# A change to a kernel

A Trainium2 kernel in raw Bass. Each change is traced through the code before it is run; then its result is given, and at the end why.

## The inputs

From the reference program:

~~~python
D_MODEL = 1024
BATCH = 1
SEQ = 512
DEPTH = 1
EPS = 1e-6
CONV_WIDTH = D_MODEL
CONV_K = 3
GDN_HEADS = 8
GDN_DK = 128
GDN_DV = 128
GDN_CONV_K = 4
GDN_CHUNK = 64
GDN_QK = GDN_HEADS * GDN_DK
GDN_VW = GDN_HEADS * GDN_DV
D_FF = 256 * ((8 * D_MODEL // 3 + 255) // 256)
FFN_CONV_K = 3
IN_SPLITS = (CONV_WIDTH, CONV_WIDTH, CONV_WIDTH, GDN_QK, GDN_QK, GDN_VW, GDN_VW, GDN_HEADS, GDN_HEADS, D_MODEL, D_MODEL)
IN_WIDTH = sum(IN_SPLITS)
CHUNK = 64
HEAD_DIM = 64
POOL_WINDOWS = (2, 4, 8, 16)
POOL_WIDTH = D_MODEL // 4
POOL_GROUP = POOL_WIDTH // len(POOL_WINDOWS)
DSA_WIDTH = 3 * D_MODEL // 8
DSA_HEADS = DSA_WIDTH // HEAD_DIM
FOX_WIDTH = 3 * D_MODEL // 8
FOX_HEADS = FOX_WIDTH // HEAD_DIM
MIX_WIDTH = POOL_WIDTH + DSA_WIDTH + FOX_WIDTH
IDX_HEADS = 8
IDX_DIM = 32
DSA_TOPK_MAX = 256
DSA_QBLOCK = 32
FOX_QBLOCK = 128
RMS_EPS = 1e-6
IN_COLS = 2 * POOL_WIDTH + 4 * DSA_WIDTH + IDX_HEADS * IDX_DIM + IDX_DIM + IDX_HEADS + 4 * FOX_WIDTH + FOX_HEADS
def setup_inputs(seed=0):
    out = dict(first_inputs(seed))
    for name, value in second_inputs(seed + 1).items():
        if name != "x":
            out[name + "_2"] = value
    return out
def setup_inputs(seed=0):
    import zlib
    import numpy as np
    out = dict(_drawn_inputs(seed))
    spreads = {}
    factors = {'gdn_norm_g': 7.622, 'norm_ffn_g': 3.721, 'norm_g_2': 5.373, 'final_g_2': 2.808}
    for name, (base, spread) in spreads.items():
        noise = np.random.default_rng([zlib.crc32(name.encode()), seed]).standard_normal(out[name].shape)
        drawn = base * np.exp(spread * noise) if base else spread * noise
        out[name] = __import__('jax').numpy.asarray(drawn.astype(out[name].dtype))
    for name, factor in factors.items():
        out[name] = (out[name] * factor).astype(out[name].dtype)
    return out
~~~

## The kernel

This version passes the check below. Parts that the changes do not touch are left out, as marked.

~~~python
from contextlib import ExitStack
import concourse.bass as bass
from concourse import mybir
P = 128
F32 = mybir.dt.float32
F32R = mybir.dt.float32r
ALU = mybir.AluOpType
ACT = mybir.ActivationFunctionType
AX_X = mybir.AxisListType.X
ds = bass.ds
T = 512
TC = T // P
D = 1024
KD = D // P
HEADS = 8
FF = 2816
FB = FF // P
EPS = 1e-6
NEG = -1.0e30
A_BG, A_CG, A_XV, A_Q, A_K, A_V, A_Z = (i * D for i in range(7))
A_AB = 7 * D
A_GA = A_AB + 2 * HEADS
A_GB = A_GA + D
H_HI, H_LO = 0, KD
YA_HI, YA_LO = 2 * KD, 3 * KD
YB_HI, YB_LO = 4 * KD, 5 * KD
MIX_HI, MIX_LO = 2 * KD, 3 * KD
FF_CUT = (12, 10)
FF_HI, FF_LO = 2 * KD, 4 * KD
SLOTS_A = 4 * KD
C_G, C_NEGE, C_E, C_BETA, C_BKD, C_EL = (TC * i for i in range(6))
N_COL = 6 * TC
N_TAP = 3 * 4 + 3
R_MIX_G = 0
R_CONV_A = 8
R_CONV_G = 32
R_FFN_G = 128
R_CONV_F = 136
R_FIN_G = R_CONV_F + 3 * 2 * FB
R_G2 = R_FIN_G + 8
R_PSC = R_G2 + 8
R_GDN_G = R_PSC + 2
R_END = R_GDN_G + 1
PAR_DMAS = 13
HX = 6
GROUPS = HX
IDX_HEADS = 8
TOPK = 128
FILL, TAKEN = -3.0e38, -3.3e38
B_PV, B_PG, B_DQ, B_DK, B_DV, B_DG, B_IQ = 0, 256, 512, 896, 1280, 1664, 2048
B_IK, B_IW, B_FQ, B_FK, B_FV, B_FG, B_FF = 2304, 2336, 2344, 2728, 3112, 3496, 3880
B_END = B_FF + HX
SEL_AT = [P * c * (c + 1) // 2 for c in range(TC + 1)]
Z_UNITS = ([("iwff", 0, 0), ("ik", 0, B_IK), ("iq", 0, B_IQ), ("iq", 1, B_IQ + P)]
# ... lines 55 to 57 left out
W_ORDER = (5, 6, 7, 2, 3, 4, 0, 1)
MASKED = -3.0e38
def readers():
    n = {"act": 0, "dve": 0}
    out = []
    for what, _, _ in Z_UNITS:
        who = "dve" if what == "k" else "act"
        n[who] += 1
        out.append((who, n[who]))
    return out
Z_READER = readers()
def reads_of(what):
    return [count for (name, _, _), (_, count) in zip(Z_UNITS, Z_READER) if name == what]
Q_READ, V_READ, G_READ, PV_READ, PG_READ = (reads_of(w) for w in ("q", "v", "g", "pv", "pg"))
# ... lines 72 to 102 left out
    def __init__(self, eng, sem):
        self.eng, self.sem, self.base, self.n = eng, sem, 0, 0
    def link(self, ins):
        ins.then_inc(self.sem, 1)
        self.n += 1
        self.eng.wait_ge(self.sem, self.base + self.n)
    def enter(self, i, per):
        self.at, self.base, self.n, self.per = self.base + self.n, self.base + self.n + i * per, 0, per
    def leave(self, turns):
        assert self.n == self.per, (self.n, self.per)
        self.base, self.n = self.at + turns * self.per, 0
def hybrid_block_kernel(nc, x, norm_mix_g, w_in, conv_a_w, gdn_conv_w, gdn_A_log, gdn_dt_bias, gdn_norm_g,
                        w_a_out, w_b_out, w_o, norm_ffn_g, w_up, ffn_conv_w, w_down, norm_final_g,
                        w_in_2, norm_g_2, pool_w_2, pool_scale_2, fox_bf_2, w_out_2, final_g_2, out):
    with ExitStack() as ctx:
        def sb(name, shape, dt=F32):
            return ctx.enter_context(nc.sbuf_tensor(name, shape, dt))
        def sem(name):
            return ctx.enter_context(nc.semaphore(name))
# ... lines 122 to 134 left out
        Vt = sb("Vt", [P, TC, P])
        KT = sb("KT", [P, TC, P])
        QT = sb("QT", [P, TC, P])
        dec = sb("dec", [P, TC, P])
        LT = sb("LT", [P, TC, P])
        AT = sb("AT", [P, TC, P])
        Ti = sb("Ti", [P, TC, P])
        Ui = sb("Ui", [P, TC, P])
        Yb = sb("Yb", [P, TC, P])
        S = sb("S", [P, P])
        vn = sb("vn", [P, P])
        vd = sb("vd", [P, P])
        Rr = sb("Rr", [P, P])
        qs = sb("qs", [P, P])
        ident = sb("ident", [P, P])
        ones = sb("ones", [P, P])
        triu = sb("triu", [P, P])
        tril = sb("tril", [P, P])
        negT = sb("negT", [P, P])
        lev = sb("lev", [P, 7, P])
        negm1 = sb("negm1", [P, P])
        par = sb("par", [P, R_END])
        hcols = sb("hcols", [P, HEADS, N_COL])
        htaps = sb("htaps", [P, HEADS, N_TAP])
        hc = sb("hc", [P, N_COL])
# ... lines 160 to 162 left out
        ss = sb("ss", [P, 4, TC])
        rr = sb("rr", [P, 8, TC])
        mhalf = sb("mhalf", [P, 2 * TC])
        eps_one = sb("eps_one", [P, TC])
        eps_head = sb("eps_head", [P, TC])
        small = sb("small", [P, 80])
        guard = nc.sbuf_tensor("act_b", [P, 2 * KD, T], F32R)
        act_b = guard.__enter__()
        guard.__exit__(None, None, None)
        selb = sb("selb", [P, SEL_AT[TC]])
        pT = sb("pT", [P, TC, T])
        cbias = sb("cbias", [P, T])
        vraw = sb("vraw", [P, T])
        pw = sb("pw", [P, 2, P])
        gfin = sb("gfin", [P, D])
        frow = sb("frow", [HX, 2, T])
        wk = sb("wk", [P, D])
        outs = gate[:, 0:4, :].rearrange("p (c a) t -> p c (a t)", c=2)
        def slot(n):
            return act_a[:, n, :] if n < SLOTS_A else act_b[:, n - SLOTS_A, :]
        def flat(t):
            return t[:].rearrange("p c j -> p (c j)")
        def ring(g, what):
            return gate[:, 4 * (g % 2) + what, :]
# ... lines 187 to 196 left out
        gb = ctx.enter_context(nc.psum_tensor("gb", [P, 4, T], F32))
        gd = ctx.enter_context(nc.psum_tensor("gd", [P, 4, T], F32))
        xin = gate[:].rearrange("p (c a) t -> p c (a t)", c=TC)
        prow = Kt[:].rearrange("p c j -> p (c j)")
        def wide(ap):
            return ap.unsqueeze(2).to_broadcast([P, TC, P])
        def over(ap):
            return ap.unsqueeze(1).to_broadcast([P, TC, P])
        def bank(t):
            return t.rearrange("p (c j) -> p c j", c=TC)
        raw_landed = [sem(f"raw_landed{i}") for i in range(4)]
        hi_ready = sem("hi_ready")
# ... lines 209 to 264 left out
        u_ready = sem("u_ready")
        u_turned = sem("u_turned")
        t_first = sem("t_first")
        t_ready = sem("t_ready")
# ... lines 269 to 281 left out
        qs_ready = sem("qs_ready")
        o_ready = sem("o_ready")
        osq_ready = sem("osq_ready")
        oss_ready = sem("oss_ready")
        or_ready = sem("or_ready")
        on_ready = sem("on_ready")
        o_turned = sem("o_turned")
        yb_ready = sem("yb_ready")
        yb_hi = sem("yb_hi")
        yb_lo = sem("yb_lo")
# ... lines 292 to 341 left out
        def blocks(w):
            return w[0].rearrange("(k p) n -> p k n", p=P)
        w_in_v, w_a_v, w_b_v, w_o_v = blocks(w_in), blocks(w_a_out), blocks(w_b_out), blocks(w_o)
        w_up_v, w_dn_v = blocks(w_up), blocks(w_down)
        N_AB = 0
        N_B = 1
        N_C1 = N_B + 8 * HEADS
        N_C2 = N_C1 + KD
        N_D = N_C2 + 2 * KD
        N_UP = [N_D + KD, 0]
        N_DN = [N_UP[0] + 2 * FF_CUT[0], 0]
        N_UP[1] = N_DN[0] + 2 * KD
        N_DN[1] = N_UP[1] + 2 * FF_CUT[1]
        N_Z = N_DN[1] + 2 * KD
        N_W = N_Z + len(Z_UNITS)
        plan = schedule()
        R_C2 = KD
        R_D = R_C2 + KD
        R_UP = [R_D + KD, R_D + KD + FF_CUT[0] + KD]
        R_DN = [R_UP[0] + FF_CUT[0], R_UP[1] + FF_CUT[1]]
        B_COLS = (A_Q, A_K, A_V, A_CG, A_XV, A_BG, A_GA, A_Z)
# ... lines 363 to 365 left out
            def load(n, i, src, k=KD):
                if not isinstance(n, int) or n >= 4:
                    sp.wait_ge(split_ready, n - 3)
                dst = raw[:, i % 4, 0:k * P].rearrange("p (k n) -> p k n", k=k)
                sp.dma_start(dst, src).then_inc(raw_landed[i % 4], 16)
# ... lines 371 to 392 left out
            def column(less):
                return ds(sp.snap(past) + less, P)
            def head_loads(h):
                for s in range(8):
                    load(N_B + 8 * h + s, N_B + s, w_in_v[:, :, column(B_COLS[s] - 3 * P)])
                sp.reg_add(past, past, P)
# ... lines 399 to 461 left out
        def _(pe):
            def unit(n, i, b, k0, rhs_hi, rhs_lo, kn=KD, first=True, last=True, parts=1, ready=None):
                pe.wait_ge(split_ready, n + 1)
                todo = []
                for k in range(kn):
                    hi = whi[:, i % 2, k * P:k * P + P]
                    lo = wlo[:, i % 2, k * P:k * P + P]
                    a, c = slot(rhs_hi + k0 + k), slot(rhs_lo + k0 + k)
                    todo += [(hi, a), (hi, c), (lo, a)]
                each = len(todo) // parts
                for m, (l, r) in enumerate(todo):
                    if ready and m % 3 == 0:
                        pe.wait_ge(ready[0], ready[1] + m // 3 + 1)
                    ins = pe.matmul(gb[:, b, :], l, r, start=(first and m == 0), stop=(last and m == len(todo) - 1))
                    if m == len(todo) - 1:
                        ins.then_inc(unit_done, 1)
                    if (m + 1) % each == 0:
                        yield
            def whole(*a, **k):
                for _ in unit(*a, **k):
                    pass
            def norm_sum(n, ring, start, stop, bank=0):
                pe.wait_ge(xsq_ready, n + 1)
                pe.matmul(gd[:, bank, :], ones[:], (cx, ca)[ring][:], start=start, stop=stop).then_inc(xsq_used, 1)
            def norm_spread(norm, banks=(1,)):
                pe.wait_ge(xr_ready, norm + 1)
                for i, b in enumerate(banks):
                    for c in range(TC):
                        ins = pe.matmul(gd[:, b, c * P:c * P + P], rr[:, 4 + i, c:c + 1].to_broadcast([P, P]), ident[:],
                                        start=True, stop=True)
                ins.then_inc(xrb_ready, 1)
# ... lines 493 to 516 left out
            def step(g, h):
# ... lines 518 to 554 left out
                elif g == 6:
                    pe.wait_ge(u_ready, 7 * h + 1)
                    pe.wait_ge(lt_ready, 2 * h + 2)
                    for c in range(TC):
                        ins = pe.transpose(gd[:, 3, c * P:c * P + P], Ui[:, c, :], ident[:])
                    ins.then_inc(u_turned, 1)
                elif 7 <= g <= 18 and g % 2:
# ... lines 562 to 564 left out
                    else:
                        pe.wait_ge(t_ready, 5 * h + l)
                    for c in range(TC):
                        ins = pe.matmul(gd[:, 0, c * P:c * P + P], LT[:, c, :], Ti[:, c, :], start=True, stop=True)
                    ins.then_inc(y_done, 1)
                elif 7 <= g <= 18:
                    l = (g - 8) // 2
                    pe.wait_ge(ym_ready, 6 * h + l + 1)
                    if l == 0:
                        pe.wait_ge(vtok_ready, h + 1)
                    if l < 5:
                        for c in range(TC):
                            pe.matmul(gd[:, 1, c * P:c * P + P], Ui[:, c, :], Yb[:, c, :], start=True, stop=True)
                    for c in range(TC):
                        ins = pe.matmul(gd[:, 2, c * P:c * P + P], Yb[:, c, :], Ui[:, c, :], start=True, stop=True)
                    ins.then_inc(z_done, 1)
                elif 19 <= g <= 29:
                    c = (g - 18) // 3
                    what = (g - 18) % 3
                    if what == 0:
                        pe.wait_ge(s_ready, 3 * h + c)
                        pe.matmul(gd[:, 0, 0:P], KT[:, c, :], S[:], start=True, stop=True)
                        pe.matmul(gd[:, 0, P:2 * P], QT[:, c, :], S[:], start=True, stop=True).then_inc(ks_done, 1)
                    elif what == 1:
                        if c == 0:
                            pe.wait_ge(u_ready, 7 * h + 7)
                            rhs = Vt[:, 0, :]
                        else:
                            pe.wait_ge(rhs_ready, 3 * h + c)
                            rhs = Rr[:]
                        pe.matmul(gd[:, 3, 0:P], Ui[:, c, :], rhs, start=True, stop=True).then_inc(vn_done, 1)
                    else:
                        if c < TC - 1:
                            pe.wait_ge(vd_ready, 3 * h + c + 1)
                            pe.matmul(gd[:, 2, 0:P], Kt[:, c, :], vd[:], start=True, stop=True).then_inc(su_done, 1)
                        pe.wait_ge(vn_ready, 4 * h + c + 1)
                        if c >= 1:
                            pe.wait_ge(o_ready, 4 * h + c)
                        pe.matmul(gd[:, 1, 0:P], AT[:, c, :], vn[:], start=True, stop=True).then_inc(av_done, 1)
                elif g == 31:
                    pe.wait_ge(on_ready, h + 1)
                    for c in range(TC):
                        ins = pe.transpose(gd[:, 2, c * P:c * P + P], LT[:, c, :], ident[:])
                    ins.then_inc(o_turned, 1)
            def head(h, peeled):
                for s in range(8):
                    if peeled and s == 0:
                        pe.wait_ge(ab_g, 1)
                        pe.matmul(gd[:, 0, 0:HEADS * TC], triu[:], sm[:, 0, 0:HEADS * TC], start=True, stop=True)
                        pe.matmul(gd[:, 0, P:P + HEADS * TC], ones[:], sm[:, 0, 0:HEADS * TC],
                                  start=True, stop=True).then_inc(gcum_done, 1)
                        continue
                    if s >= 4:
                        free, count = ((conv_done, 3 * h + 1), (conv_done, 3 * h + 2), (conv_done, 3 * h + 3),
                                       (cg_copied, h + 1))[s - 4]
                        pe.wait_ge(free, count)
                    elif not peeled:
                        pe.wait_ge((cg_ready, ya_ready, ga_ready, z_ready)[s], h)
                    elif s == 3:
                        pe.wait_ge(ab_ready, 1)
                    u = unit(N_B + 8 * h + s, N_B + s, s % 4, 0, H_HI, H_LO, parts=4)
                    for m in range(4):
                        next(u)
                        if s >= 3:
                            step((s - 3) * 4 + m, h)
                        elif not peeled:
                            step(20 + s * 4 + m, h - 1)
                    for _ in u:
                        pass
            head(0, True)
            with pe.Fori(1, HEADS) as h:
                head(h, False)
            pe.wait_ge(ya_lo, HEADS)
            for j in range(KD):
                if j < 4:
                    pe.wait_ge((cg_ready, ya_ready, ga_ready, z_ready)[j], HEADS)
                else:
                    pe.wait_ge(out_read, j - 3)
                u = unit(N_C1 + j, N_C1 + j, j % 4, 0, YA_HI, YA_LO, parts=4)
                for m in range(4):
                    next(u)
                    if j < 3:
                        step(20 + j * 4 + m, HEADS - 1)
                for _ in u:
                    pass
            with pe.Fori(0, KD // 2) as i:
                for q in range(2):
                    pe.wait_ge(out_read, 2 * i + (R_C2 + q - 1))
                    whole(N_C2 + 4 * i + 2 * q, N_C2 + 2 * q, 2 * q, 0, H_HI, H_LO)
                    pe.wait_ge(yb_lo, HEADS)
                    whole(N_C2 + 4 * i + 2 * q + 1, N_C2 + 2 * q + 1, 2 * q + 1, 0, YB_HI, YB_LO)
            for j in range(KD):
                pe.wait_ge(out_read, R_D + (j - 3 if j >= 4 else -1 if j < 2 else 0))
                u = unit(N_D + j, N_D + j, j % 4, 0, MIX_HI, MIX_LO, parts=2, ready=(mix_lo, 0) if j == 0 else None)
                next(u)
# ... lines 660 to 665 left out
            def down(f, i, sums=False):
                kh = FF_CUT[f] // 2
                for q in range(2):
                    pe.wait_ge(out_read, 2 * i + (R_DN[f] + q - 1))
                    for s in range(2):
                        pe.wait_ge(up_lo, f * FF_CUT[0] + kh * (s + 1))
                        whole(N_DN[f] + 4 * i + 2 * q + s, N_DN[f] + 2 * q + s, q,
                              s * kh, FF_HI, FF_LO, kn=kh, first=(s == 0), last=(s == 1))
                        if sums and s == 0 and not (isinstance(i, int) and i == 0 and q == 0):
                            stream_sums(2 * i + q - 1)
            def stream_sums(j):
                peeled = isinstance(j, int)
                for i, b in ((0, 0), (1, 2)):
                    norm_sum(2 * j + (2 * KD + i), i, peeled and j == 0, peeled and j == KD - 1, b)
# ... lines 680 to 786 left out
            def place(c, half):
                b = 2 * c + half
                return gb[:, b, :] if b < 4 else gd[:, b - 4, :]
# ... lines 790 to 815 left out
        def _(sc):
            own = Steps(sc, act_order)
            def split(n, i, k=KD):
                sc.wait_ge(raw_landed[i % 4], (n + 4 - i % 4) * 4)
                if not isinstance(n, int) or n >= 2:
                    sc.wait_ge(unit_done, n - 1)
                sc.activation(whi[:, i % 2, 0:k * P], raw[:, i % 4, 0:k * P], ACT.Copy).then_inc(hi_ready, 1)
            def norm_square(n, ring, src, gain=1.0):
                if not isinstance(n, int) or n >= 2:
                    sc.wait_ge(xsq_used, n - 1)
                sc.activation((cx, ca)[ring][:], src, ACT.Square, scale=gain).then_inc(xsq_ready, 1)
            def norm_split(norm):
                for k in range(KD):
                    sc.wait_ge(hn_ready, KD * norm + k + 1)
                    sc.activation(act_a[:, H_HI + k, :], (qc, kc, vc)[k % 3][:], ACT.Copy).then_inc(hn_hi, 1)
# ... lines 831 to 849 left out
            def step(g, h):
                if g == 0:
                    for i, dst in ((0, Ti), (1, Ui)):
                        sc.wait_ge(kq_turned, 2 * h + 1 + i)
                        sc.activation(dst[:], bank(gd[:, i, :]), ACT.Square).then_inc(sq_ready, 1)
                elif g == 2:
                    sc.wait_ge(arg_ready, h + 1)
                    sc.activation(dec[:], dec[:], ACT.Exp).then_inc(dec_ready, 1)
                elif g == 3:
                    for i, dst in ((0, KT), (1, QT)):
                        sc.wait_ge(back_done, 2 * h + 1 + i)
                        sc.activation(dst[:], bank(gd[:, i, :]), ACT.Copy,
                                      scale=(1.0, float(P) ** -0.5)[i]).then_inc(kt_ready, 1)
                elif g == 5:
                    sc.wait_ge(v_turned, h + 1)
                    sc.activation(Vt[:], bank(gd[:, 1, :]), ACT.Copy).then_inc(vtok_ready, 1)
                elif g == 6:
                    sc.wait_ge(u_turned, h + 1)
                    sc.activation(Ti[:], bank(gd[:, 3, :]), ACT.Copy).then_inc(t_first, 1)
                elif 19 <= g <= 29:
                    c = (g - 18) // 3
                    what = (g - 18) % 3
                    if what == 0:
                        sc.wait_ge(rhs_ready, 3 * h + c)
                        sc.activation(qs[:], gd[:, 0, P:2 * P], ACT.Copy, scale=hc[:, C_E + c:C_E + c + 1]).then_inc(qs_ready, 1)
                    elif what == 1:
                        sc.wait_ge(vn_done, 4 * h + c + 1)
                        if c < TC - 1:
                            sc.activation(vd[:], gd[:, 3, 0:P], ACT.Copy,
                                          scale=hc[:, C_BKD + c:C_BKD + c + 1]).then_inc(vd_ready, 1)
                        sc.activation(vn[:], gd[:, 3, 0:P], ACT.Copy, scale=hc[:, C_BETA + c:C_BETA + c + 1]).then_inc(vn_ready, 1)
                elif g == 30:
                    sc.wait_ge(o_ready, 4 * h + 4)
                    sc.activation(Ti[:], LT[:], ACT.Square).then_inc(osq_ready, 1)
                elif g == 31:
                    sc.wait_ge(yb_ready, h + 1)
                    sc.activation(act_b[:, ds(h + (YB_HI - SLOTS_A), 1), :].rearrange("p a t -> p (a t)"),
                                  Yb[:].rearrange("p c j -> p (c j)"), ACT.Copy).then_inc(yb_hi, 1)
            def first_half(h, s):
                sc.wait_ge(unit_done, N_B + 8 * h + s + 1)
                if s < 3:
                    if s == 0:
                        sc.wait_ge(taps_ready, h + 1)
                    sc.activation((qc, kc, vc)[s][:], gb[:, s, :], ACT.Copy,
                                  scale=hw[:, 4 * s + 3:4 * s + 4]).then_inc(tap_first, 1)
                elif s == 3:
                    if not (isinstance(h, int) and h == 0):
                        sc.wait_ge(ya_lo, h)
                    sc.activation(cx[:], gb[:, 3, :], ACT.Copy).then_inc(cg_copied, 1)
                elif s == 6:
                    sc.activation(gate[:, ds(h, 1), :].rearrange("p a t -> p (a t)"), gb[:, 2, :], ACT.Tanh,
                                  scale=0.5).then_inc(ga_ready, 1)
                elif s == 7:
                    if not (isinstance(h, int) and h == 0):
                        sc.wait_ge(yb_ready, h)
                    sc.activation(zs[:], gb[:, 3, :], ACT.Silu).then_inc(z_ready, 1)
            def second_half(h, s):
                if s < 3:
                    sc.wait_ge(conv_done, 3 * h + s + 1)
                    dst = (qc, kc, vc)[s]
                    sc.activation(dst[:], dst[:], ACT.Silu).then_inc(conv_silu, 1)
                elif s == 5:
                    sc.wait_ge(ya_ready, h + 1)
                    sc.activation(act_a[:, ds(h + YA_HI, 1), :].rearrange("p a t -> p (a t)"), ca[:],
                                  ACT.Copy).then_inc(ya_hi, 1)
            def head(h, peeled):
                for s in range(8):
                    if not (peeled and s == 0):
                        split(N_B + 8 * h + s + 1, N_B + s + 1)
                    for m in range(4):
                        if m == 1:
                            if s > 0:
                                first_half(h, s - 1)
                            elif not peeled:
                                first_half(h - 1, 7)
                        if m == 3 and s > 0:
                            second_half(h, s - 1)
                        if s >= 3:
                            step((s - 3) * 4 + m, h)
                        elif not peeled:
                            step(20 + s * 4 + m, h - 1)
# ... lines 931 to 937 left out
                        first_half(HEADS - 1, 7)
                    if j < 3:
                        step(20 + j * 4 + m, HEADS - 1)
            split(N_C2 + 1, N_C2 + 1)
            with sc.Fori(0, KD // 2) as i:
                for q in range(2):
                    sc.wait_ge(unit_done, N_C2 + 4 * i + 2 * q + 1)
                    sc.activation((qc, kc)[q][:], gb[:, 2 * q, :], ACT.Tanh, scale=0.5).then_inc(gb_tanh, 1)
                    split(N_C2 + 4 * i + 2 * q + 2, N_C2 + 2 * q + 2)
                    sc.wait_ge(mix_ready, 2 * i + q + 1)
                    sc.activation(act_a[:, ds(2 * i + (MIX_HI + q), 1), :].rearrange("p a t -> p (a t)"), (qc, kc)[q][:],
                                  ACT.Copy, scale=0.5).then_inc(mix_hi, 1)
                    split(N_C2 + 4 * i + 2 * q + 3, N_C2 + 2 * q + 3)
            for j in range(KD):
# ... lines 952 to 1028 left out
            def mixed(i, k):
                sc.wait_ge(ot_ready, i + 1)
                sc.activation(act_a[:, MIX_HI + k, :], ot[:], ACT.Copy).then_inc(m_hi, 1)
# ... lines 1032 to 1101 left out
        def _(dve):
            own = Steps(dve, dve_order)
            link = own.link
            def split(n, i, k=KD):
                dve.wait_ge(hi_ready, n + 1)
                dve.tensor_tensor(wlo[:, i % 2, 0:k * P], raw[:, i % 4, 0:k * P],
                                  whi[:, i % 2, 0:k * P].bitcast(F32), ALU.subtract).then_inc(split_ready, 1)
            def log1p(e, s, t, out_):
                link(dve.tensor_scalar(s, e, 2.0, None, ALU.add))
                link(dve.reciprocal(s, s))
                link(dve.tensor_tensor(s, s, e, ALU.mult))
                link(dve.tensor_tensor(t, s, s, ALU.mult))
                link(dve.tensor_scalar(out_, t, 1.0 / 17, None, ALU.mult))
                for c in range(15, 1, -2):
                    link(dve.scalar_tensor_tensor(out_, out_, 1.0 / c, t, ALU.add, ALU.mult))
                link(dve.scalar_tensor_tensor(out_, out_, 1.0, s, ALU.add, ALU.mult))
                link(dve.tensor_scalar(out_, out_, 2.0, None, ALU.mult))
            def sum_positions(b=0, tmp=Yb):
                link(dve.tensor_tensor(tmp[:], bank(gd[:, b, :]), over(ident[:]), ALU.mult))
                return dve.tensor_reduce(ss[:, b // 2, :], tmp[:], AX_X, ALU.add)
            def normalise(norm, g0, b=1):
                dve.wait_ge(xrb_ready, norm + 1)
                def low_part(k):
                    dve.wait_ge(hn_hi, KD * norm + k + 1)
                    dve.tensor_tensor(act_a[:, H_LO + k, :], (qc, kc, vc)[k % 3][:], act_a[:, H_HI + k, :].bitcast(F32),
                                      ALU.subtract).then_inc(h_ready, 1)
# ... lines 1128 to 1172 left out
            link(dve.tensor_copy(sm[:, 6, 0:32], gd[:, 0, P:P + 32]))
            dve.tensor_tensor(sm[:, 7, 0:32], sm[:, 6, 0:32], sm[:, 5, 0:32], ALU.subtract).then_inc(gcum_sb, 1)
            dve.wait_ge(cols_exp, 1)
            cols = lambda at: hcols[:, :, at:at + TC]
# ... lines 1177 to 1182 left out
            def step(g, h):
                if g == 0:
                    if not (isinstance(h, int) and h == 0):
                        dve.wait_ge(o_turned, h)
                    dve.tensor_copy(hc[:], hcols[:, ds(h, 1), :].rearrange("p a n -> p (a n)")).then_inc(hc_ready, 1)
                    for i, src in ((0, Ti), (1, Ui)):
                        dve.wait_ge(sq_ready, 2 * h + 1 + i)
                        dve.tensor_reduce(ss[:, i, :], src[:], AX_X, ALU.add).then_inc(ss_ready, 1)
                elif g == 1:
                    dve.wait_ge(gb_done, h + 1)
                    link(dve.tensor_tensor(dec[:], bank(gd[:, 3, :]), wide(hc[:, C_G:C_G + TC]), ALU.subtract))
                    dve.tensor_tensor(dec[:], dec[:], over(negT[:]), ALU.add).then_inc(arg_ready, 1)
                elif g == 2:
                    for i, dst in ((0, Kt), (1, Yb)):
                        dve.wait_ge(r_ready, 2 * h + 1 + i)
                        dve.tensor_tensor(dst[:], bank(gd[:, i, :]), wide(rr[:, 2 + i, :]), ALU.mult).then_inc(tok_ready, 1)
                elif g == 4:
                    dve.wait_ge(kk_done, 2 * h + 1)
                    dve.wait_ge(decb_ready, h + 1)
                    dve.tensor_tensor(LT[:], bank(gd[:, 2, :]), LT[:], ALU.mult).then_inc(lt_ready, 1)
                    dve.wait_ge(lt_ready, 2 * h + 1)
                    link(dve.tensor_tensor(Ui[:], LT[:], over(negm1[:]), ALU.mult))
                    dve.tensor_tensor(Ui[:], Ui[:], over(ident[:]), ALU.add).then_inc(u_ready, 1)
                    dve.wait_ge(kk_done, 2 * h + 2)
                    dve.tensor_tensor(AT[:], bank(gd[:, 3, :]), dec[:], ALU.mult).then_inc(lt_ready, 1)
                elif 7 <= g <= 18 and g % 2:
                    l = (g - 7) // 2
                    dve.wait_ge(y_done, 6 * h + l + 1)
                    dve.tensor_tensor(Yb[:], bank(gd[:, 0, :]), over(lev[:, l, :]), ALU.mult).then_inc(ym_ready, 1)
                elif 7 <= g <= 18:
                    l = (g - 8) // 2
                    dve.wait_ge(z_done, 6 * h + l + 1)
                    if l < 5:
                        dve.tensor_tensor(Ti[:], Ti[:], bank(gd[:, 1, :]), ALU.subtract).then_inc(t_ready, 1)
                    dve.tensor_tensor(Ui[:], Ui[:], bank(gd[:, 2, :]), ALU.subtract).then_inc(u_ready, 1)
                elif 19 <= g <= 29:
                    c = (g - 18) // 3
                    what = (g - 18) % 3
# ... lines 1221 to 1224 left out
                    elif what == 2:
                        if c < TC - 1:
                            dve.wait_ge(su_done, 3 * h + c + 1)
                        if c == 0:
                            dve.tensor_copy(S[:], gd[:, 2, 0:P]).then_inc(s_ready, 1)
                            dve.wait_ge(av_done, 4 * h + c + 1)
                            dve.tensor_copy(LT[:, 0, :], gd[:, 1, 0:P]).then_inc(o_ready, 1)
                        else:
                            if c < TC - 1:
                                dve.scalar_tensor_tensor(S[:], S[:], hc[:, C_EL + c:C_EL + c + 1], gd[:, 2, 0:P],
                                                         ALU.mult, ALU.add).then_inc(s_ready, 1)
                            dve.wait_ge(av_done, 4 * h + c + 1)
                            dve.wait_ge(qs_ready, 3 * h + c)
                            dve.tensor_tensor(LT[:, c, :], gd[:, 1, 0:P], qs[:], ALU.add).then_inc(o_ready, 1)
                elif g == 30:
                    dve.wait_ge(osq_ready, h + 1)
                    dve.tensor_reduce(ss[:, 2, :], Ti[:], AX_X, ALU.add).then_inc(oss_ready, 1)
                    dve.wait_ge(or_ready, h + 1)
                    dve.tensor_tensor(LT[:], LT[:], wide(rr[:, 5, :]), ALU.mult).then_inc(on_ready, 1)
                elif g == 31:
                    dve.wait_ge(o_turned, h + 1)
                    yb = Yb[:].rearrange("p c j -> p (c j)")
                    dve.wait_ge(z_ready, h + 1)
                    dve.scalar_tensor_tensor(yb, gd[:, 2, :], par[:, R_GDN_G:R_GDN_G + 1], zs[:],
                                             ALU.mult, ALU.mult).then_inc(yb_ready, 1)
                    dve.wait_ge(yb_hi, h + 1)
                    dve.tensor_tensor(act_b[:, ds(h + (YB_LO - SLOTS_A), 1), :].rearrange("p a t -> p (a t)"), yb,
                                      act_b[:, ds(h + (YB_HI - SLOTS_A), 1), :].rearrange("p a t -> p (a t)").bitcast(F32),
                                      ALU.subtract).then_inc(yb_lo, 1)
            def after(h, s):
                if s < 3:
                    dve.wait_ge(tap_first, 3 * h + s + 1)
                    dst = (qc, kc, vc)[s]
                    for a in range(1, 4):
                        ins = dve.scalar_tensor_tensor(dst[:, a:T], gb[:, s, 0:T - a], hw[:, 4 * s + 3 - a:4 * s + 4 - a],
                                                       dst[:, a:T], ALU.mult, ALU.add)
                        if a < 3:
                            link(ins)
                    ins.then_inc(conv_done, 1)
                elif s == 4:
                    dve.wait_ge(unit_done, N_B + 8 * h + s + 1)
                    dve.wait_ge(cg_copied, h + 1)
                    dve.tensor_tensor(cx[:], gb[:, 0, :], cx[:], ALU.mult).then_inc(cg_ready, 1)
                    dve.wait_ge(cg_ready, h + 1)
                    link(dve.tensor_scalar(ca[:], cx[:], hw[:, 14:15], None, ALU.mult))
                    for a in range(1, 3):
                        link(dve.scalar_tensor_tensor(ca[:, a:T], cx[:, 0:T - a], hw[:, 14 - a:15 - a], ca[:, a:T],
                                                      ALU.mult, ALU.add))
                elif s == 5:
                    dve.wait_ge(unit_done, N_B + 8 * h + s + 1)
                    dve.tensor_tensor(ca[:], ca[:], gb[:, 1, :], ALU.mult).then_inc(ya_ready, 1)
                    dve.wait_ge(ya_hi, h + 1)
                    dve.tensor_tensor(act_a[:, ds(h + YA_LO, 1), :].rearrange("p a t -> p (a t)"), ca[:],
                                      act_a[:, ds(h + YA_HI, 1), :].rearrange("p a t -> p (a t)").bitcast(F32),
                                      ALU.subtract).then_inc(ya_lo, 1)
            def head(h, peeled):
                dve.tensor_copy(hw[:], htaps[:, ds(h, 1), :].rearrange("p a n -> p (a n)")).then_inc(taps_ready, 1)
                for s in range(8):
                    if not (peeled and s == 0):
                        split(N_B + 8 * h + s + 1, N_B + s + 1)
                    for m in range(4):
                        if s > 0 and m == (3 if s == 6 else 1):
                            after(h, s - 1)
                        if s >= 3:
                            step((s - 3) * 4 + m, h)
                        elif not peeled:
                            step(20 + s * 4 + m, h - 1)
# ... lines 1292 to 1296 left out
            for j in range(KD):
                split(N_C1 + j + 1, N_C1 + j + 1)
                if j < 3:
                    for m in range(4):
                        step(20 + j * 4 + m, HEADS - 1)
                dve.wait_ge(ga_ready, HEADS)
                dve.wait_ge(unit_done, N_C1 + j + 1)
                dve.scalar_tensor_tensor(gate[:, j, :], gate[:, j, :], 1.0, gb[:, j % 4, :],
                                         ALU.add, ALU.mult).then_inc(out_read, 1)
            dve.wait_ge(out_read, KD)
            split(N_C2 + 1, N_C2 + 1)
            with dve.Fori(0, KD // 2) as i:
                for q in range(2):
# ... lines 1310 to 1318 left out
                    dve.scalar_tensor_tensor(act_a[:, ds(2 * i + (MIX_LO + q), 1), :].rearrange("p a t -> p (a t)"), m[:], 0.5,
                                             act_a[:, ds(2 * i + (MIX_HI + q), 1), :].rearrange("p a t -> p (a t)").bitcast(F32),
                                             ALU.mult, ALU.subtract).then_inc(mix_lo, 1)
                    split(N_C2 + 4 * i + 2 * q + 3, N_C2 + 2 * q + 3)
            for j in range(KD):
# ... lines 1324 to 1447 left out
            def low(i, k):
                dve.wait_ge(m_hi, i + 1)
                dve.tensor_tensor(act_a[:, MIX_LO + k, :], ot[:], act_a[:, MIX_HI + k, :].bitcast(F32),
                                  ALU.subtract).then_inc(m_lo, 1)
# ... lines 1452 to 1480 left out
            def pool_out(b):
                dve.wait_ge(pool_done, b + 1)
                dve.wait_ge(z_read, PG_READ[b])
                dve.wait_ge(m_lo, GROUPS + b)
                dve.scalar_tensor_tensor(ot[:], gb[:, (len(Z_UNITS) - 4 + b) % 4, :], par[:, R_PSC + b:R_PSC + b + 1], sg[b][:],
                                         ALU.mult, ALU.mult).then_inc(ot_ready, 1)
                low(GROUPS + b, b)
# ... lines 1488 to 1510 left out
        def _(pool):
            own = Steps(pool, pool_order)
            link = own.link
            def keep(out_, in_, pattern, base, mult, op=ALU.is_ge, fill=0.0):
                link(pool.affine_select(out=out_, in_=in_, pattern=pattern, compare_op=op, fill=fill,
                                        base=base, channel_multiplier=mult))
# ... lines 1517 to 1529 left out
                w = 2 << l
                v = lev[:, l, :].rearrange("p (b j) -> p b j", j=w)
                keep(v, tril[:].rearrange("p (b j) -> p b j", j=w), [[w, P // w], [0, w]], w - 1, -1)
            link(pool.tensor_copy(lev[:, 6, :], tril[:]))
            for l in range(6):
                link(pool.tensor_tensor(lev[:, l, :], lev[:, l + 1, :], lev[:, l, :], ALU.subtract))
            keep(negm1[:].rearrange("p (b j) -> p b j", j=2), triu[:].rearrange("p (b j) -> p b j", j=2),
                 [[-2, P // 2], [0, 2]], 0, 1)
            pool.tensor_tensor(negm1[:], ident[:], negm1[:], ALU.subtract).then_inc(masks_ready, 1)
            def rsqrt(dst, src, tmp, scale):
                link(pool.tensor_scalar(tmp, src, scale, EPS, ALU.mult, ALU.add))
                return pool.tensor_tensor(dst, tmp, mhalf[:, 0:TC], ALU.pow)
            def model_norm(norm):
                pool.wait_ge(xss_ready, norm + 1)
                rsqrt(rr[:, 4, :], ss[:, 0, :], rr[:, 0, :], 1.0 / D).then_inc(xr_ready, 1)
            model_norm(0)
            def rsqrt_sum(dst, src, tmp, guard):
                link(pool.tensor_tensor(tmp, src, guard[:], ALU.add))
                return pool.tensor_tensor(dst, tmp, mhalf[:, 0:TC], ALU.pow)
            def head_a(h):
                pool.wait_ge(ss_ready, 2 * h + 1)
                rsqrt_sum(rr[:, 2, :], ss[:, 0, :], rr[:, 0, :], eps_one).then_inc(r_ready, 1)
                pool.wait_ge(ss_ready, 2 * h + 2)
                rsqrt_sum(rr[:, 3, :], ss[:, 1, :], rr[:, 1, :], eps_one).then_inc(r_ready, 1)
                pool.wait_ge(hc_ready, h + 1)
                pool.wait_ge(dec_ready, h + 1)
                pool.tensor_tensor(LT[:], dec[:], wide(hc[:, C_BETA:C_BETA + TC]), ALU.mult).then_inc(decb_ready, 1)
            def head_b(h):
                pool.wait_ge(oss_ready, h + 1)
                rsqrt_sum(rr[:, 5, :], ss[:, 2, :], rr[:, 6, :], eps_head).then_inc(or_ready, 1)
# ... lines 1560 to 1598 left out
            def decay_rows(g):
                for i in range(2):
                    r = 64 - 64 * i
                    h = 2 * g + i
                    pool.dma_start(ring(g, i)[r + 32:r + 33, :], frow[h:h + 1, 0, :]).then_inc(f_put[g], 16)
                    pool.dma_start(ring(g, 2 + i)[r:r + 1, :], frow[h:h + 1, 1, :]).then_inc(f_put[g], 16)
# ... lines 1605 to 1617 left out
_INS = ["x", "norm_mix_g", "w_in", "conv_a_w", "gdn_conv_w", "gdn_A_log", "gdn_dt_bias", "gdn_norm_g", "w_a_out",
        "w_b_out", "w_o", "norm_ffn_g", "w_up", "ffn_conv_w", "w_down", "norm_final_g", "w_in_2", "norm_g_2",
        "pool_w_2", "pool_scale_2", "fox_bf_2", "w_out_2", "final_g_2"]
def kernel(**inputs):
# ... lines 1622 to 1627 left out
    for name in _INS:
        a = _np.ascontiguousarray(inputs[name])
        arrays[f"in_{name}_dram"] = a
        args.append(nc.dram_tensor(f"in_{name}_dram", a.shape, _mybir.dt.from_np(a.dtype), kind="ExternalInput").ap())
    args.append(nc.dram_tensor("out_0_dram", (1, T, D), F32, kind="ExternalOutput").ap())
# ... lines 1633 to 1636 left out
~~~

## The check

Each version is built for the chip and then run in the instruction-level simulator with its race detector on. The run must end, and the outputs must be finite and agree with the reference within bounds. A version can fail by a data race, a semaphore race, a deadlock, NaN or inf, wrong values, a read of memory that it has not written, or a refusal by the build. The simulator fills memory that was never written with NaN and refuses most reads of bytes that still belong to an earlier tile.

## Change 1, to the kernel above

~~~diff
--- before.py
+++ after.py
@@ -177,6 +177,8 @@
         gfin = sb("gfin", [P, D])
         frow = sb("frow", [HX, 2, T])
         wk = sb("wk", [P, D])
+        ob = wk[:, 0:T].rearrange("p (c j) -> p c j", c=TC)
+        yb = wk[:, T:2 * T]
         outs = gate[:, 0:4, :].rearrange("p (c a) t -> p c (a t)", c=2)
         def slot(n):
             return act_a[:, n, :] if n < SLOTS_A else act_b[:, n - SLOTS_A, :]
@@ -202,6 +204,10 @@
             return ap.unsqueeze(2).to_broadcast([P, TC, P])
         def over(ap):
             return ap.unsqueeze(1).to_broadcast([P, TC, P])
+        def halved(ap, l, right=0):
+            w = 2 << l
+            v = ap.rearrange("p (b j) -> p b j", j=2 * w)
+            return v[:, :, right * w:right * w + w]
         def bank(t):
             return t.rearrange("p (c j) -> p c j", c=TC)
         raw_landed = [sem(f"raw_landed{i}") for i in range(4)]
@@ -565,7 +571,8 @@
                     else:
                         pe.wait_ge(t_ready, 5 * h + l)
                     for c in range(TC):
-                        ins = pe.matmul(gd[:, 0, c * P:c * P + P], LT[:, c, :], Ti[:, c, :], start=True, stop=True)
+                        ins = pe.matmul(halved(gd[:, 0, c * P:c * P + P], l), LT[:, c, :], halved(Ti[:, c, :], l),
+                                        start=True, stop=True)
                     ins.then_inc(y_done, 1)
                 elif 7 <= g <= 18:
                     l = (g - 8) // 2
@@ -574,9 +581,11 @@
                         pe.wait_ge(vtok_ready, h + 1)
                     if l < 5:
                         for c in range(TC):
-                            pe.matmul(gd[:, 1, c * P:c * P + P], Ui[:, c, :], Yb[:, c, :], start=True, stop=True)
+                            pe.matmul(halved(gd[:, 1, c * P:c * P + P], l), Ui[:, c, :], halved(Yb[:, c, :], l),
+                                      start=True, stop=True)
                     for c in range(TC):
-                        ins = pe.matmul(gd[:, 2, c * P:c * P + P], Yb[:, c, :], Ui[:, c, :], start=True, stop=True)
+                        ins = pe.matmul(halved(gd[:, 2, c * P:c * P + P], l, 1), Yb[:, c, :], halved(Ui[:, c, :], l, 1),
+                                        start=True, stop=True)
                     ins.then_inc(z_done, 1)
                 elif 19 <= g <= 29:
                     c = (g - 18) // 3
@@ -601,10 +610,10 @@
                         if c >= 1:
                             pe.wait_ge(o_ready, 4 * h + c)
                         pe.matmul(gd[:, 1, 0:P], AT[:, c, :], vn[:], start=True, stop=True).then_inc(av_done, 1)
-                elif g == 31:
+                elif g == 32:
                     pe.wait_ge(on_ready, h + 1)
                     for c in range(TC):
-                        ins = pe.transpose(gd[:, 2, c * P:c * P + P], LT[:, c, :], ident[:])
+                        ins = pe.transpose(gd[:, 2, c * P:c * P + P], ob[:, c, :], ident[:])
                     ins.then_inc(o_turned, 1)
             def head(h, peeled):
                 for s in range(8):
@@ -625,6 +634,8 @@
                     u = unit(N_B + 8 * h + s, N_B + s, s % 4, 0, H_HI, H_LO, parts=4)
                     for m in range(4):
                         next(u)
+                        if s == 3 and m == 2 and not peeled:
+                            step(32, h - 1)
                         if s >= 3:
                             step((s - 3) * 4 + m, h)
                         elif not peeled:
@@ -645,6 +656,8 @@
                     next(u)
                     if j < 3:
                         step(20 + j * 4 + m, HEADS - 1)
+                    elif j == 3 and m == 2:
+                        step(32, HEADS - 1)
                 for _ in u:
                     pass
             with pe.Fori(0, KD // 2) as i:
@@ -880,11 +893,13 @@
                         sc.activation(vn[:], gd[:, 3, 0:P], ACT.Copy, scale=hc[:, C_BETA + c:C_BETA + c + 1]).then_inc(vn_ready, 1)
                 elif g == 30:
                     sc.wait_ge(o_ready, 4 * h + 4)
-                    sc.activation(Ti[:], LT[:], ACT.Square).then_inc(osq_ready, 1)
-                elif g == 31:
+                    if not (isinstance(h, int) and h == 0):
+                        sc.wait_ge(yb_lo, h)
+                    sc.activation(yb, wk[:, 0:T], ACT.Square).then_inc(osq_ready, 1)
+                elif g == 32:
                     sc.wait_ge(yb_ready, h + 1)
                     sc.activation(act_b[:, ds(h + (YB_HI - SLOTS_A), 1), :].rearrange("p a t -> p (a t)"),
-                                  Yb[:].rearrange("p c j -> p (c j)"), ACT.Copy).then_inc(yb_hi, 1)
+                                  yb, ACT.Copy).then_inc(yb_hi, 1)
             def first_half(h, s):
                 sc.wait_ge(unit_done, N_B + 8 * h + s + 1)
                 if s < 3:
@@ -924,6 +939,8 @@
                                 first_half(h - 1, 7)
                         if m == 3 and s > 0:
                             second_half(h, s - 1)
+                        if s == 3 and m == 2 and not peeled:
+                            step(32, h - 1)
                         if s >= 3:
                             step((s - 3) * 4 + m, h)
                         elif not peeled:
@@ -938,6 +955,8 @@
                         first_half(HEADS - 1, 7)
                     if j < 3:
                         step(20 + j * 4 + m, HEADS - 1)
+                    elif j == 3 and m == 2:
+                        step(32, HEADS - 1)
             split(N_C2 + 1, N_C2 + 1)
             with sc.Fori(0, KD // 2) as i:
                 for q in range(2):
@@ -1183,7 +1202,7 @@
             def step(g, h):
                 if g == 0:
                     if not (isinstance(h, int) and h == 0):
-                        dve.wait_ge(o_turned, h)
+                        dve.wait_ge(o_ready, 4 * h)
                     dve.tensor_copy(hc[:], hcols[:, ds(h, 1), :].rearrange("p a n -> p (a n)")).then_inc(hc_ready, 1)
                     for i, src in ((0, Ti), (1, Ui)):
                         dve.wait_ge(sq_ready, 2 * h + 1 + i)
@@ -1213,8 +1232,10 @@
                     l = (g - 8) // 2
                     dve.wait_ge(z_done, 6 * h + l + 1)
                     if l < 5:
-                        dve.tensor_tensor(Ti[:], Ti[:], bank(gd[:, 1, :]), ALU.subtract).then_inc(t_ready, 1)
-                    dve.tensor_tensor(Ui[:], Ui[:], bank(gd[:, 2, :]), ALU.subtract).then_inc(u_ready, 1)
+                        tl = halved(flat(Ti), l)
+                        dve.tensor_tensor(tl, tl, halved(gd[:, 1, :], l), ALU.subtract).then_inc(t_ready, 1)
+                    ur = halved(flat(Ui), l, 1)
+                    dve.tensor_tensor(ur, ur, halved(gd[:, 2, :], l, 1), ALU.subtract).then_inc(u_ready, 1)
                 elif 19 <= g <= 29:
                     c = (g - 18) // 3
                     what = (g - 18) % 3
@@ -1228,22 +1249,22 @@
                         if c == 0:
                             dve.tensor_copy(S[:], gd[:, 2, 0:P]).then_inc(s_ready, 1)
                             dve.wait_ge(av_done, 4 * h + c + 1)
-                            dve.tensor_copy(LT[:, 0, :], gd[:, 1, 0:P]).then_inc(o_ready, 1)
+                            dve.tensor_copy(ob[:, 0, :], gd[:, 1, 0:P]).then_inc(o_ready, 1)
                         else:
                             if c < TC - 1:
                                 dve.scalar_tensor_tensor(S[:], S[:], hc[:, C_EL + c:C_EL + c + 1], gd[:, 2, 0:P],
                                                          ALU.mult, ALU.add).then_inc(s_ready, 1)
                             dve.wait_ge(av_done, 4 * h + c + 1)
                             dve.wait_ge(qs_ready, 3 * h + c)
-                            dve.tensor_tensor(LT[:, c, :], gd[:, 1, 0:P], qs[:], ALU.add).then_inc(o_ready, 1)
+                            dve.tensor_tensor(ob[:, c, :], gd[:, 1, 0:P], qs[:], ALU.add).then_inc(o_ready, 1)
                 elif g == 30:
                     dve.wait_ge(osq_ready, h + 1)
-                    dve.tensor_reduce(ss[:, 2, :], Ti[:], AX_X, ALU.add).then_inc(oss_ready, 1)
+                    dve.tensor_reduce(ss[:, 2, :], bank(yb), AX_X, ALU.add).then_inc(oss_ready, 1)
+                elif g == 31:
                     dve.wait_ge(or_ready, h + 1)
-                    dve.tensor_tensor(LT[:], LT[:], wide(rr[:, 5, :]), ALU.mult).then_inc(on_ready, 1)
-                elif g == 31:
+                    dve.tensor_tensor(ob, ob, wide(rr[:, 5, :]), ALU.mult).then_inc(on_ready, 1)
+                elif g == 32:
                     dve.wait_ge(o_turned, h + 1)
-                    yb = Yb[:].rearrange("p c j -> p (c j)")
                     dve.wait_ge(z_ready, h + 1)
                     dve.scalar_tensor_tensor(yb, gd[:, 2, :], par[:, R_GDN_G:R_GDN_G + 1], zs[:],
                                              ALU.mult, ALU.mult).then_inc(yb_ready, 1)
@@ -1285,6 +1306,8 @@
                     for m in range(4):
                         if s > 0 and m == (3 if s == 6 else 1):
                             after(h, s - 1)
+                        if s == 3 and m == 2 and not peeled:
+                            step(32, h - 1)
                         if s >= 3:
                             step((s - 3) * 4 + m, h)
                         elif not peeled:
@@ -1299,6 +1322,8 @@
                 if j < 3:
                     for m in range(4):
                         step(20 + j * 4 + m, HEADS - 1)
+                elif j == 3:
+                    step(32, HEADS - 1)
                 dve.wait_ge(ga_ready, HEADS)
                 dve.wait_ge(unit_done, N_C1 + j + 1)
                 dve.scalar_tensor_tensor(gate[:, j, :], gate[:, j, :], 1.0, gb[:, j % 4, :],
~~~

### Trace

1. Hunks in order.
 - Names: `ob = wk[:, 0:T]` as [P, 4, 128] and `yb = wk[:, T:2 * T]`, views of `wk` ([P, 1024] F32).
 - `halved`: takes the left or right w columns of every 2w columns, w = 2 << l.
 - PE y: gd bank 0, left halves only, of `Ti`. PE z: gd bank 1 left halves of `Yb`, gd bank 2 right halves of `Ui`.
 - PE transpose moves from g 31 to g 32 and reads `ob` in place of `LT`. It is called at s 3, m 2 of the next head, or at j 3, m 2 after the loop.
 - ACT g 30 squares `ob` into `yb` after `yb_lo >= h`. ACT g 32 copies `yb` to the YB_HI slot.
 - DVE g 0 waits `o_ready >= 4h` in place of `o_turned >= h`.
 - DVE level updates touch half columns of `Ti` and `Ui`. DVE o writes go to `ob`; the reduce reads `yb`; normalisation sits at g 31; gate product and low part sit at g 32.
 - ACT and DVE get calls of step 32 at the matching places.

2. Halved level products. For l = 0, w = 2, `halved` gives 32 blocks of 4 with 2 taken, so 64 columns per chunk. For l = 3, w = 16: 4 blocks of 32, 16 taken. For l = 5, w = 64: one block of 128, 64 taken. Over the 512-wide bank, l = 5 gives 4 blocks of 128, which agree with the chunk boundaries. Input and output shapes of each matmul agree, the outputs stay in one bank, and the partitions come from dim 0.

3. Does the DVE read stale columns of bank 0? `dve.tensor_tensor(Yb[:], bank(gd[:, 0, :]), over(lev[:, l, :]), ALU.mult)` reads the right halves too, which the new matmul leaves alone. They hold an earlier result: g 3 has `sc.activation(dst[:], bank(gd[:, i, :]) ...)` reading all of bank 0, so it was written and finite. `lev[l]` comes from `tensor_tensor(lev[l + 1] - lev[l])` over block-lower-triangular masks. It is nonzero only for rows in the right half and columns in the left half of a 2w block, so the stale columns are multiplied by 0.

4. Are the dropped halves of z really zero? `Yb` is nonzero only in left columns, so the `Ti` update has only left columns. For `Ui`, the product `Yb.T @ Ui` takes rows k of the right half. `Ui` at level l is upper within blocks of w, so for those k its columns are in the right half. The restriction loses nothing. `start=True` writes each addressed column afresh, so accumulate bits do not matter. This part closes.

5. Bank 2 around the later transpose. Step 32 of head h-1 runs before step 2 of head h. The next visible reader of bank 2 is DVE g 4, `bank(gd[:, 2, :]), LT[:]`; the PE writer of it is left out (partly left out: step). ACT waits `yb_ready >= h` in step 32 and only later, at g 3, increments `kt_ready`. A product over KT must follow that increment, so it would also follow the DVE's read of bank 2. No conflict is shown by the printed lines.

6. Is `hc` rewritten too early? DVE g 0 for head h waits `o_ready >= 4h`, the last o of head h-1. That o needs `av_done`, which needs `vn`, and `qs_ready`; these are the last readers of `hc` on ACT. The wait closes it. `LT` is free too: its y matmuls were done before the o steps, and the o tile is no longer there.

7. Lifetime of `zs`. `first_half(h, 7)` waits `yb_ready >= h` and runs at s 0, m 1 of head h+1. Step 32 of head h-1 was already issued in head h at s 3. The count is reached, with no cycle. At the tail, step 32 for head 7 at j = 3 comes after `first_half(HEADS - 1, 7)` at an earlier place (partly left out) and is called on PE, ACT and DVE.

8. Where do the bytes of `wk` lie? `act_b = guard.__enter__()` is followed at once by `guard.__exit__(None, None, None)`, so the tensors declared next reuse its space. `act_b` is 16 * 512 * 4 = 32768 bytes per partition. The followers in order:
 - selb: 1280 * 4 = 5120, ends 5120.
 - pT: 8192, ends 13312.
 - cbias: 2048, ends 15360.
 - vraw: 2048, ends 17408.
 - pw: 1024, ends 18432.
 - gfin: 4096, ends 22528.
 - frow: 2 * 512 * 4 = 4096, ends 26624.
 - wk: 4096, ends 30720.
 A slot of `act_b` is 2048 bytes and 26624 / 2048 = 13. So `ob` is exactly `act_b[:, 13, :]` and `yb` is exactly `act_b[:, 14, :]`, if the freed range is reused from its start.

9. Is `act_b` live in this phase? YB_HI - SLOTS_A = 32 - 32 = 0, so heads 0 to 7 put the high part in slots 0 to 7. YB_LO - SLOTS_A = 40 - 32 = 8, so the low part of head h goes to slot 8 + h. Slot 13 is the low part of head 5, and slot 14 that of head 6. In the previous version `wk` had no use in the printed lines of the head phase, so the overlay was harmless there.

10. Run of the heads.
 - Heads 0 to 4: low parts go to slots 8 to 12, with no overlap.
 - Head 5: step 32 writes its low part to slot 13, over `ob`, after the transpose (`o_turned`) has read it. Value correct at this moment.
 - Head 6: at c = 0, `dve.tensor_copy(ob[:, 0, :], gd[:, 1, 0:P])` overwrites slot 13, and c = 1 to 3 overwrite the rest. The low part of head 5 is lost. Step 32 then writes the low part of head 6 in place on slot 14.
 - Head 7: the ACT Square into `yb` waits `yb_lo >= 7`, then overwrites slot 14. The gate product writes it again, and the low part of head 7 goes to slot 15.
 At the end slot 13 holds head 7's normalised o by token, and slot 14 holds head 7's full gated y.

11. Does any line read the slots before the loss? The only visible reader is `whole(N_C2 + 4 * i + 2 * q + 1, ..., YB_HI, YB_LO)` behind `pe.wait_ge(yb_lo, HEADS)`, after all heads. `unit` multiplies whi by `slot(rhs_lo + k)`, so k = 5 and k = 6 add full-size values where a small rounding remainder belongs. The error is of the order of the branch itself, in all 8 output blocks, and flows through the mix to the output.

12. Could a race be reported first? The rewrites of slot 13 are on the DVE, whose earlier write of it incremented `yb_lo`. ACT waits `yb_lo >= h` before the Square, and `yb_hi` is waited before the DVE's in-place subtract at head 6. `on_ready`, `o_turned` and `yb_lo` are among the semaphores that order the remaining pairs. All bytes are written and finite, so neither NaN nor an unwritten read arises from this.

13. Forecast. The level halving and the later transpose hold up. The fault is the choice of `wk`, which shares bytes with YB_LO slots 13 and 14: the low parts of heads 5 and 6 are destroyed on every schedule, with ordered accesses. Finite wrong outputs are expected. The remaining doubt is the placement of the freed range and the lines left out of `step`.

Verdict before the run: it gives wrong values (chance of passing: 5 in 100).

### Result

The version read memory that it had not written, or went out of bounds.

~~~text
RuntimeError: Attempt to read data for sbuf tensor act_b (id: 53) accessed memory that's potentially conflicting with
  - wk (line 119, 
~~~

## Trying a fix

Steps 8 and 10 found this: `ob` and `yb` on `wk` replace `act_b` slots 13 and 14. The message, cut after "line 119,", names act_b read where wk lies. The views need bytes outside `act_b`; declaring `wk` before the guard supplies them and keeps both views.

~~~diff
--- before.py
+++ after.py
@@ -167,4 +167,5 @@
         eps_head = sb("eps_head", [P, TC])
         small = sb("small", [P, 80])
+        wk = sb("wk", [P, D])
         guard = nc.sbuf_tensor("act_b", [P, 2 * KD, T], F32R)
         act_b = guard.__enter__()
@@ -177,5 +178,4 @@
         gfin = sb("gfin", [P, D])
         frow = sb("frow", [HX, 2, T])
-        wk = sb("wk", [P, D])
         ob = wk[:, 0:T].rearrange("p (c j) -> p c j", c=TC)
         yb = wk[:, T:2 * T]
~~~

`wk` then lies below `act_b`, so no write of `ob` or `yb` touches a low part, and the remaining tenants of the freed range end at 26624 of 32768 bytes. The peak grows by 4096 bytes per partition. The printed shapes and likely sizes of the left-out ones suggest about 195 KiB, below 208 KiB. The other risks are that estimate and an ordering fault hidden behind this message; the printed waits show none. Chance of passing: 84 in 100.

The patched version was refused by the build.

~~~text
AssertionError: ran out of SBUF while allocating tensor act_b (dt.float32r[128, 16, 512]); need 32768B, have 29344B (base=200000, top=229344)
  line 1658, in kernel: hybrid_block_kernel(nc, *args)
  line 171, in hybrid_block_kernel: act_b = guard.__enter__()
~~~

### A second try, on top of the first

The first try's cause is not refuted, but its patch fell short: the build stopped before any run. `act_b` needs 32768 bytes; from base=200000 to top=229344 there are 29344, so 3424 are missing. Without the moved `wk` the base is 195904, and 672 remain after `act_b`: too few for even one more 2048-byte buffer. This try lets the buffers share `act_b` without outliving a slot's content. Of the heads' parts, slots 7 and 15 receive only head 7's. Its transpose has read `ob` (`o_turned`, `yb_ready`) before the ACT writes slot 7, and the low part may replace `yb` elementwise in slot 15. With `pw` before `cbias`, `cbias` starts at 5120 + 8192 + 1024 = 14336 = 7 * 2048; a tensor after `wk` starts at 30720 = 15 * 2048.

~~~diff
--- before.py
+++ after.py
@@ -167,5 +167,4 @@
         eps_head = sb("eps_head", [P, TC])
         small = sb("small", [P, 80])
-        wk = sb("wk", [P, D])
         guard = nc.sbuf_tensor("act_b", [P, 2 * KD, T], F32R)
         act_b = guard.__enter__()
@@ -173,11 +172,12 @@
         selb = sb("selb", [P, SEL_AT[TC]])
         pT = sb("pT", [P, TC, T])
+        pw = sb("pw", [P, 2, P])
         cbias = sb("cbias", [P, T])
         vraw = sb("vraw", [P, T])
-        pw = sb("pw", [P, 2, P])
         gfin = sb("gfin", [P, D])
         frow = sb("frow", [HX, 2, T])
-        ob = wk[:, 0:T].rearrange("p (c j) -> p c j", c=TC)
-        yb = wk[:, T:2 * T]
+        wk = sb("wk", [P, D])
+        ob = cbias[:].rearrange("p (c j) -> p c j", c=TC)
+        yb = sb("yb", [P, T])[:]
         outs = gate[:, 0:4, :].rearrange("p (c a) t -> p c (a t)", c=2)
         def slot(n):
@@ -896,5 +896,5 @@
                     if not (isinstance(h, int) and h == 0):
                         sc.wait_ge(yb_lo, h)
-                    sc.activation(yb, wk[:, 0:T], ACT.Square).then_inc(osq_ready, 1)
+                    sc.activation(yb, cbias[:], ACT.Square).then_inc(osq_ready, 1)
                 elif g == 32:
                     sc.wait_ge(yb_ready, h + 1)
~~~

The followers end at 32768, exactly the extent of `act_b`, so the peak is 228672 of 229344. Every slot now ends with its own part, written through `act_b` after the last use of `ob` or `yb`. Two risks remain. `pw`, `cbias` and `vraw` shift inside slots 6 to 8, whose later loads rest on left-out waits. A tensor allocated in a left-out line after `wk` could overrun the top. Both look unlikely. Chance of passing: 77 in 100.

The patched version passed the check.

The run confirms that the shared layout fits and passes the check; the patched version was not run on a chip. It cures the fault: `ob` and `yb` leave slots 13 and 14 and keep both the later transpose and the wait `yb_lo >= h`. It gives up independence from declaration order. The first forecast's "about 195 KiB, below 208 KiB" was a guess at left-out sizes: that peak was 232768 bytes, against a top of 229344.

## Why change 1 failed

The deciding rule is the check's: most reads of bytes that still belong to another tensor are refused. The refused read is likely the one in `unit(..., YB_HI, YB_LO)`, first at k = 5.

Before the change the o tiles lay in `LT`, their squares in `Ti` and the gated product in `Yb`, all declared before `act_b` and outside its bytes. No printed line of the head phase used `wk`.

By the code, a chip would be harmed too: it would multiply the overwritten values, giving wrong results (not run).

The first patch met a second limit. `act_b` needs its full extent when it is entered, although the range is freed at once, so each tensor declared before it raises the peak, however much of the freed range stays empty.

The trace in hindsight. Steps 8 to 11 reached the cause: the overlay, the two slots, and the PE read behind `pe.wait_ge(yb_lo, HEADS)`. Their sums recount correctly.

Step 12 tested only whether the bytes had been written and ordered. It did not ask which tensor wrote them last.

At the end of the heads slots 13 and 14 were last written under the name `wk`, while `slot` reads them as `act_b`. That stops the simulator before any output is compared, so the refused read comes ahead of wrong values.

Step 13 repeated the slip by forecasting finite wrong outputs. Those describe a chip, not this check.

The patched version still lays `ob` and `yb` over `act_b` and passes. The overlay alone was not the fault: in slots 7 and 15 the last write before the later read is made through `act_b`. So the first try's "The views need bytes outside `act_b`" asked for more than the rule does.

To carry over. When a change gives an idle buffer a new use, and that buffer is declared over a freed but still used tensor, map its bytes onto the live slots. If the old name is read after the new one writes, and nothing has rewritten those bytes through the old name in between, forecast the checker's refusal, which meets most such reads, before wrong values.
